# A change to a kernel

A Trainium2 kernel in raw Bass. Each change is traced through the code before it is run; then its result is given, and at the end why.

## The inputs

From the reference program:

~~~python
D_MODEL = 2048
BATCH = 1
SEQ = 256
DEPTH = 1
SSM_WIDTH = D_MODEL // 2
SSM_GROUP = 16
SSM_GROUPS = SSM_WIDTH // SSM_GROUP
SSM_STATE = 64
DT_MIN = 0.001
DT_MAX = 0.1
ATTN_HEADS = 8
HEAD_DIM = 128
ATTN_WIDTH = ATTN_HEADS * HEAD_DIM
MOBA_BLOCK = 256
MOBA_TOPK = 3
Q_BLOCK = 128
REL_BUCKETS = 32
REL_MAX_DIST = 128
D_FF = 4 * D_MODEL
N_MOD = 6
EPS = 1e-6
NEG_INF = -1e30
IN_WIDTH = SSM_WIDTH + 3 * ATTN_WIDTH + 2 * D_MODEL
D_RNN = 2048
N_RNN_BLOCKS = 8
RNN_BLOCK = D_RNN // N_RNN_BLOCKS
CONV_WIDTH = 4
LRU_C = 8.0
N_Q_HEADS = 32
N_KV_HEADS = 4
HEAD_DIM_2 = 64
Q_GROUP = N_Q_HEADS // N_KV_HEADS
WINDOW = 128
ATTN_BLOCK = 128
ROPE_THETA = 10000.0
D_FF_2 = 4 * D_MODEL
RMS_EPS = 1e-6
NEG_INF_2 = -1e30
IN_SPLITS = (D_RNN, D_RNN, N_Q_HEADS * HEAD_DIM_2, N_KV_HEADS * HEAD_DIM_2, N_KV_HEADS * HEAD_DIM_2, D_MODEL, D_MODEL)
IN_OFFSETS = tuple(int(o) for o in np.cumsum(IN_SPLITS)[:-1])
D_IN = int(sum(IN_SPLITS))
_drawn_inputs = setup_inputs
def setup_inputs(seed=0):
    out = dict(first_inputs(seed))
    for name, value in second_inputs(seed + 1).items():
        if name != "x":
            out[name + "_2"] = value
    return out
def setup_inputs(seed=0):
    import zlib
    import numpy as np
    out = dict(_drawn_inputs(seed))
    spreads = {}
    factors = {'rel_bias': 2.681,
     'norm_mix_g': 8.0,
     'ssm_a_re': 64.0,
     'ssm_a_im': 64.0,
     'ssm_log_dt': 64.0,
     'ssm_b_re': 64.0,
     'ssm_b_im': 64.0,
     'ssm_c_re': 64.0,
     'ssm_c_im': 64.0,
     'b_glu': 35.349,
     'norm_mlp_g': 5.078,
     'b_rg_a_2': 61.472,
     'b_rg_x_2': 8.0,
     'attn_sinks_2': 4.004,
     'conv_b_2': 3.519}
    for name, (base, spread) in spreads.items():
        noise = np.random.default_rng([zlib.crc32(name.encode()), seed]).standard_normal(out[name].shape)
        drawn = base * np.exp(spread * noise) if base else spread * noise
        out[name] = __import__('jax').numpy.asarray(drawn.astype(out[name].dtype))
    for name, factor in factors.items():
        out[name] = (out[name] * factor).astype(out[name].dtype)
    return out
~~~

## The kernel

This version passes the check below. Parts that the changes do not touch are left out, as marked.

~~~python
from contextlib import ExitStack
import math
import numpy as np
import concourse.bass as bass
from concourse import mybir
from concourse.alu_op_type import AluOpType as ALU
F32 = mybir.dt.float32
F32R = mybir.dt.float32r
I32 = mybir.dt.int32
ACT = mybir.ActivationFunctionType
AX = mybir.AxisListType.X
P = 128
T = 256
# ... lines 14 to 19 left out
NADA = 64
STAGES = 8
# ... lines 22 to 30 stand in the diff
MAGIC = 12582912.0
TWO_PI = 2.0 * math.pi
# ... lines 33 to 45 left out
def constants():
    ident = np.eye(P, dtype=np.float32)
# ... lines 48 to 56 left out
    part = np.zeros((P, 4), np.float32)
# ... lines 58 to 62 left out
    return {"c_ident": ident, "c_hot": hot, "c_neg": neg, "c_part": part, "c_flip": ident[::-1], "c_mask": mask, "c_same": np.tile(np.eye(32, dtype=np.float32), (4, 4)),
# ... lines 64 to 67 left out
    def one(self):
        self.n += 1
        return self.n
class Points:
    def __init__(self, sem, *names):
        self.sem = sem
        self.value = {name: i + 1 for i, name in enumerate(names)}
    def at(self, name):
        return self.sem, self.value[name]
# ... lines 77 to 89 left out
    def __init__(self, name, i, first, units, nk, operand, ready, freed, by_token=False):
        self.name, self.i, self.first, self.units, self.nk = name, i, first, units, nk
# ... lines 92 to 116 left out
def program(nc, ctx, I, out, scr_x, scr_b):
    def sb(name, shape, dt=F32):
        return ctx.enter_context(nc.sbuf_tensor(name, shape, dt))
    def sem(name):
        return ctx.enter_context(nc.semaphore(name))
# ... lines 122 to 125 left out
    with nc.sbuf_tensor("RF", [P, 16384], F32) as RF:
        pass
    R = sb("R", [P, 16384], F32R)
    F = sb("F", [P, 24576])
    ident = sb("ident", [P, P])
    ones = sb("ones", [P, P])
    cols = sb("cols", [P, 480])
    mod = sb("mod", [P, 96])
    der = sb("der", [P, 16, 16])
    part = sb("part", [P, 4])
# ... lines 136 to 138 left out
    aacc = sb("aacc", [P, 1024])
    PS = ctx.enter_context(nc.psum_tensor("PS", [P, 8, 512], F32))
    def fv(off, n):
        return F[:, off:off + n]
    def f3(off, k, n=T):
        return F[:, off:off + k * n].rearrange("p (k n) -> p k n", k=k)
    w2 = lambda n: I[n].rearrange("o a b -> (o a) b")
    rows = lambda n: I[n].rearrange("o (k p) -> (o k) p", p=P)
# ... lines 147 to 158 stand in the diff
    ct = F[:, CT:CT + 2048].rearrange("p (c f s) -> p c f s", c=2, f=8)
    ffr = F[:, FFR:FFR + 2048].rearrange("p (r n) -> p r n", r=2)
    C_C, C_G1, C_BADA = 0, 16, 32
    C_GM, C_GF, C_SD, C_BG = 128, 144, 160, 168
    C_PRE, C_POST, C_MPRE, C_MPOST, C_LAM = 176, 192, 208, 224, 240
    C_CW, C_CB, C_BA, C_BX = 256, 320, 336, 352
# ... lines 165 to 167 left out
    cact, A1, A2, hbg, spc, hba, hbx, eps = (dcol(i) for i in range(8))
    th_c, lam9, lam10, lamz, lamz2, lamq, eps2, gfp = dcol(8), dcol(9), dcol(10), dcol(11), dcol(12), dcol(13), dcol(14, 1), dcol(15)
# ... lines 170 to 173 left out
    mag, ec, es, fr, fi = (pv(i) for i in range(5))
    dt_, th_, a_, b_, c_, d_, g_ = (pv(i) for i in range(5, 12))
    ec2, es2, ar, ai, mag2, fr2, fi2 = dt_, th_, a_, b_, c_, d_, g_
# ... lines 177 to 181 left out
    ALONE = 6
    sv_of = lambda m: sv_[m % 2 if m < ALONE else m % 4]
# ... lines 184 to 190 stand in the diff
    ct2 = [x.rearrange("p (f s) -> p f s", f=8) for x in ct2_]
    xh_ = [RF[:, 10240:11264], RF[:, 11264:12288], *ct2_]
# ... lines 193 to 202 left out
    ss2, r1 = fv(8960, 256), fv(8704, 256)
# ... lines 204 to 221 left out
    acc_done, row_done, acc_folded = sem("acc_done"), sem("row_done"), sem("acc_folded")
    c_in, small_in, x_in, hot_in, bc_in, bias_in, rope_in = (sem(n) for n in (
        "c_in", "small_in", "x_in", "hot_in", "bc_in", "bias_in", "rope_in"))
    x2_in = [sem(f"x2_in{p}") for p in range(4)]
    x_saved, bias_saved, out_saved = sem("x_saved"), sem("bias_saved"), sem("out_saved")
# ... lines 227 to 235 stand in the diff
    c_masked, b_made, m_turned, m_copied = sem("c_masked"), sem("b_made"), sem("m_turned"), sem("m_copied")
    row_copied, row_turned, modrow, acc_turned, modacc = (sem(n) for n in (
        "row_copied", "row_turned", "modrow", "acc_turned", "modacc"))
    n1_scaled, n1_hi, h_ready = sem("n1_scaled"), sem("n1_hi"), sem("h_ready")
# ... lines 240 to 351 left out
    for x in panels:
        if x.two_sums:
            x.bank = 4 * (x.i % 2)
        elif x.name in ("o", "conv") or x.name == "ff2" and x.i < 12:
            x.bank = 2 * (x.i % 4)
        elif x.name in ("KV", "Q"):
            x.bank = 4
        elif x.name == "ff2":
            x.bank = 2 * (x.i % 2)
        else:
            x.bank = 2 * (order[id(x)] % 2)
    def passed(name, i):
# ... lines 364 to 380 stand in the diff
            if x.units < 8 or x.name in ("glu", "ps", "pa"):
                return n, 7
            if 2 <= x.ids.index(n) < 5 and (x.name != "ff1" or x.i > 1):
# ... lines 384 to 386 left out
    resume, closes = 0, []
# ... lines 388 to 402 left out
    TICKS += range(len(TAKEN), NW)
    def prepared(n):
        if n < 0:
            return [at_ada[n + NADA]] + [at_unit[i] for i in EARLY.get(n + NADA, ())]
        if n < len(TAKEN):
            return []
# ... lines 409 to 417 stand in the diff
        return PS[:, ((2, 3, 5) if k < 8 else (5, 6, 7))[k % 8 % 3], 0:T]
    pair = lambda i, a, b: {i: fv(a, 1024), i + 1: fv(b, 1024)}
    tables, outputs = pair(RAWN, E0, E0 + 1024), pair(RAWN + 2, CT, CT + 1024)
    more = ((0, NXN, tables, None), (NXN, NWIDE, {**tables, **outputs}, (x_copied, 8)), (NWIDE, NSTART, outputs, (x_copied, 8)),
            (at_unit[97], at_unit[440], pair(RAWN, V, V + 1024), (y_done, 16)))
    def time_of(j):
        return next((t for t in more if t[0] <= j < t[1]), None)
    place_of, latest = [], [-1] * STAGES
    for j in range(len(units)):
# ... lines 427 to 434 left out
    def words(j):
        i = slot(j)
        return raw[:, i, :] if i < RAWN else time_of(j)[2][i]
    def before(j):
        return users[slot(j)][nth[j] - 1] if nth[j] else None
    def consumed(j):
        kind, n = units[j][0], units[j][1]
# ... lines 442 to 446 left out
    def sync_program():
        for j, (kind, n, nk, src) in enumerate(units):
# ... lines 449 to 452 left out
            sp.dma_start(words(j).rearrange("p (k n) -> p k n", k=nk), src).then_inc(raw_in[slot(j)], 16)
# ... lines 454 to 456 left out
                sp.dma_start(out[0, i * P:(i + 1) * P, q * 512:q * 512 + 512], Xt[:, i, q * 512:q * 512 + 512]).then_inc(out_saved, 16)
        sp.wait_ge(out_saved, 128)
# ... lines 459 to 466 stand in the diff
            if free[b] is not None:
                pe.wait_ge(*free[b])
        def condition():
            pe.wait_ge(c_in, 32)
            pe.transpose(PS[:, 6, 0:16], S0[0:16, :], ident[0:16, 0:16]).then_inc(p_once.sem, 1)
        def columns():
            pe.wait_ge(small_in, 16 * 18)
            pe.wait_ge(*v_once.at("ldt"))
            for i, (S, n) in enumerate(((S0, 128), (S1, 128), (S2, 112), (S3, 96))):
                t = pe.transpose(PS[:, 7, i * 128:i * 128 + n], S[0:n, :], ident[0:n, 0:n])
            t.then_inc(p_once.sem, 1)
        def bias():
# ... lines 479 to 485 stand in the diff
            for f2 in range(8):
                bank = 4 + f2 % 3
                if f2 >= 3:
                    pe.wait_ge(x_copied, f2 - 2)
                for i in range(2):
                    for j in range(2):
                        kt = 2 * f2 + j
# ... lines 493 to 497 left out
        def stats(point, src, made, read, bank=4):
            pe.wait_ge(*made)
            pe.wait_ge(*v_once.at("ones"))
            wait_bank(bank)
            pe.matmul(PS[:, bank, 0:T], ones[:, :], src, start=True, stop=True).then_inc(p_once.sem, 1)
            free[bank] = read
        def stats_by_tile(point, ahead, first, read):
            pe.wait_ge(n_sum, ahead)
            pe.wait_ge(*v_once.at("ones"))
# ... lines 507 to 513 left out
        def x_sums():
            pe.wait_ge(*v_once.at("ones"))
            wait_bank(4)
            for p in range(4):
                pe.wait_ge(sq_done, p + 1)
                for m in range(4):
                    t = pe.matmul(PS[:, 4, 0:T], ones[:, :], fv(9216 + m * T, T), start=(p + m == 0), stop=(p == m == 3))
                t.then_inc(sq_used, 1)
                yield
# ... lines 523 to 556 stand in the diff
                t = pe.matmul(PS[:, bank, j:j + 1], a[:, j * P:j * P + P], ones[:, 0:1], start=True, stop=True)
            t.then_inc(acc_turned, 1)
            free[bank] = (modacc, g + 1)
            yield
# ... lines 561 to 567 stand in the diff
            free[bank] = (modacc, g + 1)
            yield
        def b_turn():
            pe.wait_ge(bc_in, 32)
            wait_bank(5)
            wait_bank(6)
            by_p = bnat.rearrange("r (m q) -> r m q", q=16)
            for q in range(16):
# ... lines 576 to 597 stand in the diff
                pe.wait_ge(c_masked, ci + 1)
                for half in range(2):
                    wait_bank(5 + half)
                    for j in range(4):
                        t = pe.transpose(PS[:, 5 + half, j * P:j * P + P], ct[:, ci, 4 * half + j, :], ident[:, :])
                    t.then_inc(m_turned, 1)
# ... lines 604 to 608 left out
            pe.wait_ge(m_copied, 12)
# ... lines 610 to 616 left out
            t.then_inc(m_turned, 1)
# ... lines 618 to 631 left out
        def ssm():
            pe.wait_ge(m_copied, 8)
# ... lines 634 to 687 left out
        def head(hd):
# ... lines 689 to 706 left out
            pe.matmul(PS[:, ba, 128:256], vn[:, 1, vh], pt[:, 256:384], start=False, stop=True,
                      skip_group_check=True).then_inc(av_done, 1)
# ... lines 709 to 727 left out
        def pair(pr):
# ... lines 729 to 734 left out
            hs = [slice(64 * x, 64 * x + 64) for x in range(2)]
# ... lines 736 to 756 left out
            for x in range(2):
                t = pe.matmul(PS[hs[x], ba[0], 128:256], fv(VN + 256 + kv * 64, 64), pt[:, 384 * x + 256:384 * x + 384], start=False, stop=True,
                              skip_group_check=True)
# ... lines 760 to 864 left out
        def side(n):
# ... lines 866 to 870 left out
            if n == -NADA + 25:
                bias()
            if n == X_SUMS:
                new.append(x_sums())
            if n == B_TURN:
# ... lines 876 to 890 stand in the diff
                new.append(bias_tiles())
            new += [head(hd) for hd in range(8) if n == HEAD_TICK[hd]]
            new += [turn_merged(*m) for m in merges(n)]
            if n == end_of["w_out", 3]:
                stats_by_tile("stat2", SQ_RES1 + 3, 0, a_once.at("std2"))
# ... lines 896 to 924 left out
    def vector_program():
        v = vec
        def setup():
            for k in range(4):
# ... lines 929 to 934 stand in the diff
            v.wait_ge(*a_once.at("th"))
            v.scalar_tensor_tensor(cact, th_c, 1.0, PS[:, 6, 0:16], ALU.add, ALU.mult).then_inc(v_own, 1)
            v.wait_ge(v_own, vt.one())
            v.tensor_scalar(cact, cact, 0.5, None, ALU.mult).then_inc(v_once.sem, 1)
# ... lines 939 to 942 left out
        def angles():
            v.wait_ge(*a_once.at("dt"))
# ... lines 945 to 947 left out
            v.wait_ge(*a_once.at("sin"))
            one_less_two_squares(ec).then_inc(v_once.sem, 1)
# ... lines 950 to 955 stand in the diff
            v.tensor_scalar(k, x, 1.0 / TWO_PI, MAGIC, ALU.mult, ALU.add).then_inc(v_own, 1)
# ... lines 957 to 967 left out
        def inverse(std):
            v.wait_ge(*a_once.at(std))
            v.reciprocal(rstd[:, :], rstd[:, :]).then_inc(v_once.sem, 1)
        def parameters():
# ... lines 972 to 976 left out
            v.wait_ge(*a_once.at("mag"))
            v.tensor_tensor(a_, mag, ec, ALU.mult).then_inc(v_own, 1)
# ... lines 979 to 981 left out
            v.tensor_tensor(b_, mag, es, ALU.mult).then_inc(v_own, 1)
# ... lines 983 to 1020 left out
            v.tensor_tensor(fi2, fi, ar, ALU.mult).then_inc(v_own, 1)
            v.wait_ge(v_own, vt.one())
            v.tensor_tensor(fi2, mag2, fi2, ALU.add).then_inc(v_own, 1)
            v.wait_ge(v_own, vt.one())
            v.tensor_tensor(mag2, mag, mag, ALU.mult).then_inc(v_once.sem, 1)
# ... lines 1026 to 1029 left out
        def softplus():
            lam = col(C_LAM)
            v.tensor_scalar(lam9, lam, -1.0, None, ALU.mult).then_inc(v_own, 1)
            v.wait_ge(v_own, vt.one())
            v.tensor_tensor(lam10, lam9, lam, ALU.min).then_inc(v_once.sem, 1)
            for i in range(3):
                yield
            v.wait_ge(*a_once.at("lam"))
# ... lines 1038 to 1053 left out
            v.tensor_scalar(lam9, lam9, 0.0, None, ALU.max).then_inc(v_own, 1)
            v.wait_ge(v_own, vt.one())
# ... lines 1056 to 1088 stand in the diff
                for s in range(2):
                    t = v.tensor_scalar(spread[:, ci, :, s, :], csr[:, ci, :].rearrange("p (f n) -> p f n", f=8),
                                        part[:, 1 + s:2 + s], 1.0 if ci == 0 else -1.0, ALU.mult, ALU.mult)
# ... lines 1092 to 1095 left out
            bc = lambda x: x.unsqueeze(2).broadcast_to([P, 32, 32])
# ... lines 1097 to 1100 left out
            v.wait_ge(m_copied, 12)
            v.wait_ge(m_turned, 13)
            v.tensor_tensor(t0, c1, bc(ai), ALU.mult)
            v.tensor_tensor(n0, c0, bc(ar), ALU.mult).then_inc(v_own, 1)
            made = vt.one()
            yield
            v.wait_ge(v_own, made)
            v.tensor_tensor(n0, n0, t0, ALU.add)
            yield
            v.tensor_tensor(t1, c0, bc(ai), ALU.mult)
            v.tensor_tensor(n1, c1, bc(ar), ALU.mult).then_inc(v_own, 1)
            made = vt.one()
            yield
            v.wait_ge(v_own, made)
            v.tensor_tensor(n1, n1, t1, ALU.subtract).then_inc(v_once.sem, 1)
# ... lines 1116 to 1123 stand in the diff
            v.wait_ge(*v_once.at("rstd1"))
            v.wait_ge(*a_once.at("b"))
            for n in range(10):
                if n > 1:
                    k = 8 * q + n - 2
                    v.wait_ge(n1_hi, k + 1)
                    v.scalar_tensor_tensor(h.lo(k), tile(k), mod[:, k:k + 1], h.hi(k).bitcast(F32),
                                           ALU.add, ALU.subtract).then_inc(h_ready, 1)
                if n < 8:
                    k = 8 * q + n
                    if n > 2:
                        v.wait_ge(h_ready, k - 2)
                    v.scalar_tensor_tensor(tile(k), X3[:, k, :], A1[:, k:k + 1], rstd1, ALU.mult, ALU.mult).then_inc(n1_scaled, 1)
                if n == 9:
                    yield
# ... lines 1139 to 1153 stand in the diff
            v.wait_ge(y_done, 16)
# ... lines 1155 to 1161 stand in the diff
            yield
            yield
            v.wait_ge(acc_turned, g + 1)
            for q in range(4):
                rows_, sums = slice(32 * q, 32 * q + 32), PS[32 * q:32 * q + 32, bank, 0:32].rearrange("p (k b) -> p b k", b=4)
                t = v.tensor_tensor(mod[rows_, o:o + 8], sums[:, q, :], cols[rows_, C_BADA + o:C_BADA + o + 8], ALU.add)
            t.then_inc(modacc, 1)
        def ssm():
            for i in range(16):
# ... lines 1171 to 1188 left out
                v.tensor_tensor(bu[:, :, 1, :], bu[:, :, 1, :], z[:, :, 1, :], ALU.subtract).then_inc(v_own, 1)
# ... lines 1190 to 1219 left out
        def head(hd):
# ... lines 1221 to 1245 left out
            v.tensor_tensor(ya.lo(hd), PS[:, ba, 0:256], ya.hi(hd).bitcast(F32), ALU.subtract).then_inc(ya_ready, 1)
        def glu(p, x):
# ... lines 1248 to 1252 left out
            for half in range(2):
# ... lines 1254 to 1257 left out
                if half or p:
                    v.wait_ge(glu_v, 2 * p + half)
# ... lines 1260 to 1265 left out
            v.scalar_tensor_tensor(ys.lo(4 * p, 4), full, 0.5, ys.hi(4 * p, 4).bitcast(F32), ALU.mult, ALU.subtract).then_inc(ys_ready, 1)
            yield
        def banks(x):
            return PS[:, x.bank:x.bank + 2, :].rearrange("p a n -> p (a n)")
        def both_halves(x):
# ... lines 1271 to 1278 stand in the diff
                if i == 0:
                    v.wait_ge(h_ready, 16)
                    v.wait_ge(x_saved, 16)
                v.wait_ge(*a_once.at("part%d" % (2 + i)))
# ... lines 1283 to 1291 left out
        def gate2(x, off, off1, done, made, op, n0):
# ... lines 1293 to 1295 left out
            v.wait_ge(made, 4)
# ... lines 1297 to 1302 left out
            v.scalar_tensor_tensor(op.lo(4 * x.i, 4), turned_bank(x.i), 0.5, op.hi(4 * x.i, 4).bitcast(F32), ALU.mult, ALU.subtract).then_inc(mg_ready, 1)
# ... lines 1304 to 1383 left out
        def rope_tables():
            two = lambda a: a.rearrange("p (j n) -> p j n", j=2)
# ... lines 1386 to 1540 left out
        def rope(x):
# ... lines 1542 to 1563 left out
        def pair(pr):
# ... lines 1565 to 1587 left out
            two = lambda a: a.rearrange("p (a b) -> p a b", a=2)
# ... lines 1589 to 1679 left out
        def finale():
# ... lines 1681 to 1685 left out
            v.wait_ge(*a_once.at("stdf"))
# ... lines 1687 to 1691 left out
            for q in range(4):
                v.wait_ge(*((f_scaled, q + 1) if q < 3 else (o3_scaled, 1)))
                for i in range(2):
                    c = slice(q * 512, q * 512 + 512)
                    og = Ot[:, i, c] if q < 3 else og3[:, i, :]
# ... lines 1697 to 1716 stand in the diff
                v.scalar_tensor_tensor(a, r, cact[:, kt:kt + 1], a, ALU.mult, ALU.add).then_inc(acc_done, 1)
        def main(n):
            if n == -NADA:
                setup()
            for j in prepared(n):
                kind, i = units[j][0], units[j][1]
                if kind == "acc":
                    partial_sum(i, j)
                elif kind == "w":
                    v.wait_ge(hi_done, i + 1)
                    v.tensor_tensor(wlo[:, i % SPN, :], words(j), whi[:, i % SPN, :].bitcast(F32), ALU.subtract).then_inc(lo_done, 1)
        def side(n):
# ... lines 1729 to 1731 left out
            if n == -NADA + 10:
                angles()
            if n == -NADA + 13:
                new.append(parameters())
# ... lines 1736 to 1750 stand in the diff
                new.append(ssm())
            new += [gelu(ft) for ft in range(8) if n == phase_tick(13 + 8 * ft)]
# ... lines 1753 to 1808 left out
    def scalar_program():
        a = act
        def setup():
            a.dma_start(ident[:, :], I["c_ident"]).then_inc(c_in, 16)
# ... lines 1813 to 1818 stand in the diff
            a.activation(th_c, PS[:, 6, 0:16], ACT.Tanh, scale=0.5).then_inc(a_once.sem, 1)
        def columns():
            a.wait_ge(*p_once.at("cols"))
            for i, n in enumerate((128, 128, 112, 96)):
                t = a.copy(cols[:, i * 128:i * 128 + n], PS[:, 7, i * 128:i * 128 + n])
            t.then_inc(a_once.sem, 1)
            a.wait_ge(*a_once.at("cols"))
            a.activation(dt_, col(C_LD, 32), ACT.Exp).then_inc(a_once.sem, 1)
            a.wait_ge(*v_once.at("mag_arg"))
            a.activation(mag, a_, ACT.Exp).then_inc(a_once.sem, 1)
            a.wait_ge(*v_once.at("angle"))
            a.activation(es, th_, ACT.Sin)
            a.activation(ec, th_, ACT.Sin, scale=0.5).then_inc(a_once.sem, 1)
        def x_copies():
            for f2 in range(8):
                a.wait_ge(x_turned, f2 + 1)
# ... lines 1835 to 1842 stand in the diff
                    a.wait_ge(sq_used, p)
                a.activation(fv(9216, 1024), fv(XT + p * 1024, 1024), ACT.Square).then_inc(sq_done, 1)
                yield
                yield
        def b_copy():
# ... lines 1848 to 1854 stand in the diff
                yield
                yield
        def bias_save():
            a.wait_ge(*v_once.at("bias"))
            a.dma_start(scr_b, negr[0:8, :]).then_inc(bias_saved, 16)
        def x_save():
            a.wait_ge(x_copied, 8)
            a.dma_start(scr_x, fv(XT, 4096)).then_inc(x_saved, 16)
        def deviation(point):
            made = {"std1": (sq_used, 4), "std2": p_once.at("stat2"), "std4": p_once.at("stat4")}[point]
            a.wait_ge(*made)
            a.activation(rstd[:, :], PS[:, 4, 0:T], ACT.Sqrt, scale=1.0 / D, bias=eps[:, 0:1]).then_inc(a_once.sem, 1)
        def lambda_exp():
            yield
            a.wait_ge(*v_once.at("lam"))
# ... lines 1870 to 1893 stand in the diff
                for half in range(2):
                    n += 1
                    a.wait_ge(m_turned, n)
                    a.copy(ct[:, ci, 4 * half:4 * half + 4, :], PS[:, 5 + half, :].rearrange("p (a n) -> p a n", a=4)).then_inc(m_copied, 1)
# ... lines 1898 to 1900 left out
            a.wait_ge(m_turned, 13)
            a.copy(fv(SW, 256), PS[:, 6, 0:256]).then_inc(m_copied, 1)
        def norm1(q):
            for n in range(8):
                k = 8 * q + n
                a.wait_ge(n1_scaled, k + 1)
                a.activation(h.hi(k), norm_tile(k), ACT.Identity, bias=mod[:, k:k + 1]).then_inc(n1_hi, 1)
# ... lines 1908 to 1910 left out
        def copied(x, dst, done):
            a.wait_ge(*passed(x.name, x.i))
            a.copy(dst, banks(x)).then_inc(done, 1)
# ... lines 1914 to 2049 left out
        def convolve(x):
# ... lines 2051 to 2062 left out
            for m in range(4):
                k = 4 * p + m
                t = a.activation(xc3[:, k, :], full[:, m * T:m * T + T], ACT.Identity, scale=cols[:, C_CW + 48 + k:C_CW + 49 + k],
                                 bias=cols[:, C_CB + k:C_CB + k + 1])
# ... lines 2067 to 2186 left out
        def turned_x():
            for j in range(8):
                i, q = j % 2, j // 2
                a.wait_ge(f_turned, j + 1)
                a.copy(Xt[:, i, q * 512:q * 512 + 512], PS[:, 4 + j % 4, :]).then_inc(f_copied, 1)
# ... lines 2192 to 2198 left out
        def finale():
            a.wait_ge(*v_once.at("ms"))
            a.activation(rsf, rsf, ACT.Sqrt, scale=1.0 / D, bias=eps[:, 0:1]).then_inc(a_once.sem, 1)
        def main(n):
            if n == -NADA:
                setup()
            for j in prepared(n):
                if units[j][0] == "w":
# ... lines 2207 to 2210 left out
                    a.activation(whi[:, i % SPN, :], words(j), ACT.Copy).then_inc(hi_done, 1)
        def side(n):
# ... lines 2213 to 2223 left out
            if n == NEARLY + 1:
                x_save()
            if n == SOFTPLUS_TICK:
# ... lines 2227 to 2235 stand in the diff
            if n in NORM1:
                new.append(norm1(NORM1.index(n)))
# ... lines 2238 to 2511 left out
~~~

## The check

Each version is built for the chip and then run in the instruction-level simulator with its race detector on. The run must end, and the outputs must be finite and agree with the reference within bounds. A version can fail by a data race, a semaphore race, a deadlock, NaN or inf, wrong values, a read of memory that it has not written, or a refusal by the build. The simulator fills memory that was never written with NaN and refuses most reads of bytes that still belong to an earlier tile. The race detector takes semaphore waits and drains, with what follows from them, as order. Queue order serves between TensorE's matmuls and transposes, except in the row-tile case below; on another engine it does not order a compute instruction's write after an earlier compute instruction's read, whatever the distance. It also counts as data races, when nothing orders them, two engines on one PSUM bank and 32-partition quadrant, reads included; two matmuls from different row tiles of one tiling mode into one bank and quadrant; and two Pool instructions in which different Q7 cores both read or both write the same 16 partitions, the cores being counted from each operand's start partition. A wait on an engine's compute instruction covers its earlier compute instructions. Most reads of SBUF or PSUM bytes last written under another tensor's name are refused, padding included.

## Change 1, to the kernel above

~~~diff
--- before.py
+++ after.py
@@ -22,9 +22,10 @@
 ADAP = ((20, 0), (78, 16), (84, 21), (101, 29), (185, 96), (207, 96), (300, 128))
 LAG = 2
 HALF = 128
-NEARLY = 19
-TAKEN = {37 + n * 26 // 15: n for n in range(16)}
-EARLY = {a - 3: (n,) for a, n in TAKEN.items()} | {61 + n: (16 + n,) for n in range(3)}
+NTAKEN = 17
+NEARLY = NTAKEN + 3
+TAKEN = {33: 0} | {36 + n * 27 // (NTAKEN - 1): n + 1 for n in range(NTAKEN - 1)}
+EARLY = {31: (0,)} | {a - 3: (n,) for a, n in TAKEN.items() if n} | {61 + n: (NTAKEN + n,) for n in range(3)}
 NWIDE = 56
 NXN = 16
 SSM0 = 24
@@ -147,12 +148,13 @@
     XT, GA, GB, U, E0, STG, BB, SW, XN, LB, CT = 0, 0, 4096, 8192, 10240, 12288, 14336, 14336, 17408, 17408, 19456
     Q, K, V, BH, AW, GLT, XR, FFR = 10240, 12288, 14336, 16384, 18432, 20880, 10240, 0
     XC, Q2, KK, VN, ROT, GW, AWK2, GT, O = 0, 4096, 14336, 15360, 16384, 17408, 20480, 14336, 4096
+    X2 = 21504
     S0, S1, S2, S3 = (fv(STG + 128 * i, 128) for i in range(4))
     ldt = fv(STG + 512, 2)
     relb, hot, negr = fv(STG + 516, 8), fv(STG + 524, 384), fv(STG + 908, 384)
     xn = f3(XN, 2, D)
     csr = f3(BB + 1024, 2, 512)
-    bnat, bsr = fv(XN, 2048), F[:, BB:BB + 1024].rearrange("p (q c t) -> p q c t", q=16, c=2)
+    bnat, bsr = fv(X2, 2048), F[:, BB:BB + 1024].rearrange("p (q c t) -> p q c t", q=16, c=2)
     X3, u3, xr3, xc3, O3 = f3(XT, 16), f3(U, 8), f3(XR, 16), f3(XC, 16), f3(O, 16)
     q3, k3, bh, vn = f3(Q, 8), f3(K, 8), f3(BH, 8), f3(U, 2, 1024)
     lb = F[:, LB:LB + 2048].rearrange("p (c f s) -> p c f s", c=2, f=8)
@@ -184,7 +186,6 @@
     ptmp2 = quad(SW + 2560)
     ptmp16 = fv(16384, 1024).rearrange("p (k n) -> p k n", k=16)
     u_even, u_odd = (u3.rearrange("p f (c e) -> p f e c", e=2)[:, :, e, :] for e in range(2))
-    X2 = 21504
     turned32, folded, same = fv(X2, 1024), fv(X2 + 1024, 32), fv(X2 + 1056, P)
     lb2 = fv(X2, 2048).rearrange("p (c f s) -> p c f s", c=2, f=8)
     ct2_ = [fv(X2 + 2048, 1024), RF[:, 15360:16384]]
@@ -227,9 +228,9 @@
     v_own, a_own, g_own = sem("v_own"), sem("a_own"), sem("g_own")
     vt, at, gt_ = Tally(), Tally(), Tally()
     v_once = Points(sem("v_once"), "ones", "eps", "eps2", "cact", "ldt", "mag_arg", "angle", "turn", "turn2", "f", "f2",
-                    "bias", "gfp", "rstd1", "ct2", "ga0", "ga1", "ga2", "A2", "rstd2", "angle2", "rope", "lam", "spc", "ss2", "rstd3", "r1", "y", "rstd4",
+                    "bias", "row0", "gfp", "rstd1", "ct2", "ga0", "ga1", "ga2", "A2", "rstd2", "angle2", "rope", "lam", "spc", "ss2", "rstd3", "r1", "y", "rstd4",
                     "rs4", "ms", "msr", "rstdf")
-    a_once = Points(sem("a_once"), "th", "cols", "dt", "mag", "sin", "std1", "b", "part0", "part1", "part2", "part3", "part4", "std2", "sin2", "lam", "std3", "std3b",
+    a_once = Points(sem("a_once"), "th", "cols", "dt", "mag", "sin", "b", "std1", "part0", "part1", "part2", "part3", "part4", "std2", "sin2", "lam", "std3", "std3b",
                     "std4", "stdf")
     p_once = Points(sem("p_once"), "c", "cols", "b", "bias", "stat2", "stat3", "stat3b", "stat4", "stat4b")
     x_turned, x_copied, sq_done, sq_used = sem("x_turned"), sem("x_copied"), sem("sq_done"), sem("sq_used")
@@ -364,17 +365,16 @@
         return unit_done, end_of[name, i] + 1
     wada = w2("w_ada")
     units = []
-    acc_groups = [(1, 0), (1, 1), (2, 0), (2, 1), (3, 0), (3, 1), (4, 0), (4, 1), (5, 0), (5, 1)]
+    acc_groups = [(2, 0), (2, 1), (3, 0), (3, 1), (4, 0), (4, 1), (5, 0), (5, 1)]
     def ada_src(g, q, kt):
         return wada[kt * P:(kt + 1) * P, g * D + q * 1024:g * D + q * 1024 + 1024].rearrange("p (k n) -> p k n", k=1)
     def weight_unit(n):
         return "w", n, 4 if panel_of[n].nk == 4 else 2, unit_src[n]
     for a in range(NADA):
-        kt, q = a % 32 // 2, a // 32
-        units.append(("acc", 16 * q + kt, 1, ada_src(1, q, kt)) if a % 2 == 0 else ("row", 16 * q + kt, 1, ada_src(0, q, kt)))
+        units.append(("row", a, 1, ada_src(a % 2, a // 32, a % 32 // 2)))
         units += [weight_unit(n) for n in EARLY.get(a, ())]
     NSTART = len(units)
-    extra = [("acc", 32 + 16 * n + kt, 1, ada_src(g, q, kt)) for n, (g, q) in enumerate(acc_groups[2:]) for kt in range(16)]
+    extra = [("acc", 16 * n + kt, 1, ada_src(g, q, kt)) for n, (g, q) in enumerate(acc_groups) for kt in range(16)]
     def close_at(n):
         while True:
             x = panel_of[n]
@@ -409,9 +409,9 @@
         first = max(NSTART, at_unit[min(n - 1 + LOOK, NW - 1)] + 1)
         return range(first, at_unit[min(n + LOOK, NW - 1)] + 1)
     acc_tick = {units[j][1]: n for n in TICKS for j in prepared(n) if units[j][0] == "acc"}
-    close_tick = [-32, len(TAKEN)] + [n for n, bank in closes]
-    assert all(acc_tick[16 * g + 15] < close_tick[g] for g in range(2, 10))
-    close_bank = [4, 4] + [bank for n, bank in closes]
+    close_tick = [n for n, bank in closes]
+    assert all(acc_tick[16 * g + 15] < close_tick[g] for g in range(8))
+    close_bank = [bank for n, bank in closes]
     row_bank, row_close_bank = (0, 7), (2, 5)
     rstd1 = PS[:, 4, T:2 * T]
     def norm_tile(k):
@@ -459,8 +459,10 @@
         sp.wait_ge(x_saved, 16)
         sp.wait_ge(bias_saved, 16)
     X_TURN, COLUMNS, X_SUMS = -NADA + 6, -NADA + 10, -NADA + 12
-    B_TURN, MATRICES, MATRICES_C = -NADA + 24, -NADA + 40, len(TAKEN) + 4
-    ROW_CLOSE, NORM1 = [-32, len(TAKEN)], [-31, len(TAKEN) + 1]
+    B_TURN, MATRICES_C = -NADA + 11, len(TAKEN) + 2
+    MATRIX = (-NADA + 17, -NADA + 18, -NADA + 19, -NADA + 37)
+    MATRIX_TURN = (-NADA + 23, -NADA + 26, -NADA + 30, -NADA + 40)
+    ROW_CLOSE, NORM1 = [-33, len(TAKEN)], [-32, len(TAKEN) + 1]
     def tensor_program():
         free = {b: (h_ready, 8) if b in (2, 3) else None for b in range(8)}
         def wait_bank(b):
@@ -479,7 +481,7 @@
             pe.wait_ge(hot_in, 64)
             pe.wait_ge(*a_once.at("cols"))
             pe.matmul(PS[0:8, 7, 0:384], relb[0:32, :], hot[0:32, :], start=True, stop=True).then_inc(p_once.sem, 1)
-            free[7] = v_once.at("bias")
+            free[7] = v_once.at("row0")
         def x_turn():
             pe.wait_ge(x_in, 32)
             pe.wait_ge(*v_once.at("cact"))
@@ -523,34 +525,34 @@
                 yield
             free[4] = a_once.at("std1")
         def row_matmuls(n, j):
-            q, kt = n // 16, n % 16
+            q, g, kt = n // 32, n % 2, n % 32 // 2
             pe.wait_ge(*landed(j))
             if n == 0:
                 pe.wait_ge(*v_once.at("cact"))
-            if q and kt == 0:
+            if n == 32:
                 wait_bank(row_bank[1])
             for part in range(4):
                 o = 32 * part
-                t = pe.matmul(PS[o:o + 1, row_bank[q], 0:T], cact[:, kt:kt + 1], words(j)[:, part * T:part * T + T],
-                              start=(kt == 0), stop=(kt == 15))
+                t = pe.matmul(PS[o:o + 1, row_bank[q], g * T:g * T + T], cact[:, kt:kt + 1], words(j)[:, part * T:part * T + T],
+                              start=(n % 32 == 0), stop=(kt == 15), skip_group_check=True)
             t.then_inc(row_done, 1)
         def row_close(q):
             bank = row_close_bank[q]
             pe.wait_ge(row_copied, q + 1)
             if q:
                 wait_bank(bank)
-                wait_bank(bank + 1)
-            for j in range(8):
-                half, c = j % 2, j // 2
-                o = 32 * half
-                t = pe.matmul(PS[:, bank + half, c:c + 1], aacc[o:o + 1, c * P:c * P + P], ones[o:o + 1, 0:1], start=True, stop=True)
+            for g in range(2):
+                for c in range(2):
+                    o = 512 * q + T * g + P * c
+                    t = pe.matmul(PS[:, bank, 8 * g + 4 * c:8 * g + 4 * c + 4], aacc[:, o:o + P], ident[:, 0:P:32],
+                                  start=(g + c == 0), stop=True, skip_group_check=True)
             t.then_inc(row_turned, 1)
             if q:
                 for bank in (4, 5, 6, 7):
                     free[bank] = (h_ready, 16)
             yield
         def acc_close(g, bank):
-            a = fv(U + 1024 * g, 1024) if g < 2 else aacc[:, :]
+            a = aacc[:, :]
             pe.wait_ge(acc_done, 16 * g + 16)
             wait_bank(bank)
             for j in range(8):
@@ -561,7 +563,7 @@
         def acc_fold(g, bank):
             yield
             yield
-            pe.wait_ge(acc_folded, g - 2)
+            pe.wait_ge(acc_folded, g)
             pe.wait_ge(bias_in, 16 * 10)
             wait_bank(bank)
             pe.matmul(PS[:, bank, 0:32], same, folded, start=True, stop=True).then_inc(acc_turned, 1)
@@ -576,22 +578,15 @@
                 t = pe.transpose(PS[:, 5 + q // 8, q % 8 * 64:q % 8 * 64 + 64], by_p[0:64, :, q], ident[0:64, 0:64])
             t.then_inc(p_once.sem, 1)
             free[5] = free[6] = a_once.at("b")
-        def matrices():
-            for i in range(4):
-                yield
-            n = 0
-            for k in (2, 3, 0, 1):
-                xh = xh_[k].rearrange("p (f s) -> p f s", f=8)
-                pe.wait_ge(b_made, n // 2 + 1)
-                for half in range(2):
-                    wait_bank(5 + half)
-                    for j in range(4):
-                        t = pe.transpose(PS[:, 5 + half, j * P:j * P + P], xh[:, 4 * half + j, :], ident[:, :])
-                    t.then_inc(m_turned, 1)
-                    n += 1
-                    free[5 + half] = (m_copied, n)
-                    yield
-                yield
+        def matrix(m):
+            xh = xh_[(2, 3, 0, 1)[m]].rearrange("p (f s) -> p f s", f=8)
+            pe.wait_ge(b_made, m + 1)
+            for half in range(2):
+                wait_bank(5 + half)
+                for j in range(4):
+                    t = pe.transpose(PS[:, 5 + half, j * P:j * P + P], xh[:, 4 * half + j, :], ident[:, :])
+                t.then_inc(m_turned, 1)
+                free[5 + half] = (m_copied, 2 * m + half + 1)
         def matrices_c():
             n = 8
             for ci in range(2):
@@ -876,15 +871,15 @@
                 b_turn()
             if n == NORM1[0]:
                 free[5] = h_ready, 8
-            if n == MATRICES:
-                new.append(matrices())
-            if n == MATRICES_C + 1:
+            if n in MATRIX_TURN:
+                matrix(MATRIX_TURN.index(n))
+            if n == MATRICES_C + 2:
                 new.append(matrices_c())
             if n == SSM0:
                 new.append(ssm())
             for g, t in enumerate(close_tick):
                 if n == t:
-                    new.append((acc_close if g < 3 else acc_fold)(g, close_bank[g]))
+                    new.append((acc_fold if g else acc_close)(g, close_bank[g]))
             if n in ROW_CLOSE:
                 new.append(row_close(ROW_CLOSE.index(n)))
             if n == end_of["k", 0] + 2:
@@ -929,6 +924,7 @@
                 t = v.memset(xh_[k], 0.0)
             t.then_inc(v_own, 1)
             vt.one()
+            v.memset(PS[:, row_bank[0], :], 0.0)
             v.memset(ones[:, :], 1.0).then_inc(v_once.sem, 1)
             v.memset(eps, 1e-6).then_inc(v_once.sem, 1)
             v.memset(eps2, 1e-12).then_inc(v_once.sem, 1)
@@ -950,6 +946,8 @@
         def bias():
             v.wait_ge(*p_once.at("bias"))
             v.tensor_tensor(negr[0:8, :], PS[0:8, 7, 0:384], negr[0:8, :], ALU.add).then_inc(v_once.sem, 1)
+            v.wait_ge(*v_once.at("bias"))
+            v.memset(PS[:, row_bank[1], :], 0.0).then_inc(v_once.sem, 1)
             v.tensor_tensor(gfp, gfc, col(C_PRE), ALU.mult).then_inc(v_once.sem, 1)
         def reduce_angle(x, k):
             v.wait_ge(v_own, vt.one())
@@ -1056,33 +1054,30 @@
             v.scalar_tensor_tensor(lam9, lamq, 2.0, lam9, ALU.mult, ALU.add).then_inc(v_own, 1)
             v.wait_ge(v_own, vt.one())
             v.tensor_scalar(spc, lam9, -4.0, None, ALU.mult).then_inc(v_once.sem, 1)
-        def matrices():
+        def matrix(n):
+            k = (2, 3, 0, 1)[n]
             m_ = fv(18432, 1024).rearrange("p (c t q) -> p c t q", c=2, t=32)
             bc = lambda x: x.unsqueeze(2).broadcast_to([P, 32, 16])
             bre, bim = (bsr[:, :, i, :].rearrange("p q t -> p t q") for i in range(2))
-            v.wait_ge(*a_once.at("b"))
-            v.wait_ge(x_copied, 8)
-            v.wait_ge(*v_once.at("f2"))
-            for n, k in enumerate((2, 3, 0, 1)):
-                a, b, op = ((bre, bim, ALU.subtract), (bim, bre, ALU.add))[k % 2]
-                if n:
-                    v.wait_ge(b_made, n)
-                cr, cm = (fr, fi) if k < 2 else (fr2, fi2)
-                xh = xh_[k].rearrange("p (t s q) -> p t s q", t=32, s=2)
-                v.tensor_tensor(m_[:, 0], a, bc(cr), ALU.mult)
-                yield
-                v.tensor_tensor(m_[:, 1], b, bc(cm), ALU.mult).then_inc(v_own, 1)
-                made = vt.one()
-                yield
-                v.wait_ge(v_own, made)
-                for s in range(2):
-                    hs = slice(64 * s, 64 * s + 64)
-                    t = v.tensor_tensor(xh[hs, :, s, :], m_[hs, 0], m_[hs, 1], op)
-                t.then_inc(b_made, 1)
-                yield
+            a, b, op = ((bre, bim, ALU.subtract), (bim, bre, ALU.add))[k % 2]
+            if n == 0:
+                v.wait_ge(*a_once.at("b"))
+                v.wait_ge(x_copied, 8)
+                v.wait_ge(*v_once.at("f2"))
+            else:
+                v.wait_ge(b_made, n)
+            cr, cm = (fr, fi) if k < 2 else (fr2, fi2)
+            xh = xh_[k].rearrange("p (t s q) -> p t s q", t=32, s=2)
+            v.tensor_tensor(m_[:, 0], a, bc(cr), ALU.mult)
+            v.tensor_tensor(m_[:, 1], b, bc(cm), ALU.mult).then_inc(v_own, 1)
+            v.wait_ge(v_own, vt.one())
+            for s in range(2):
+                hs = slice(64 * s, 64 * s + 64)
+                t = v.tensor_tensor(xh[hs, :, s, :], m_[hs, 0], m_[hs, 1], op)
+            t.then_inc(b_made, 1)
         def matrices_c():
             spread = F[:, CT:CT + 2048].rearrange("p (c f s n) -> p c f s n", c=2, f=8, s=2)
-            v.wait_ge(row_done, 32)
+            v.wait_ge(row_done, 64)
             v.wait_ge(bc_in, 64)
             v.wait_ge(hot_in, 64)
             for ci in range(2):
@@ -1116,8 +1111,9 @@
         def norm1(q):
             s8 = slice(8 * q, 8 * q + 8)
             tile = norm_tile
-            v.wait_ge(modacc, q + 1)
             v.wait_ge(modrow, q + 1)
+            if q == 0:
+                v.wait_ge(m_copied, 6)
             v.scalar_tensor_tensor(A1[:, s8], mod[:, 16 + 8 * q:24 + 8 * q], 1.0, cols[:, C_G1 + 8 * q:C_G1 + 8 * q + 8],
                                    ALU.add, ALU.mult).then_inc(v_own, 1)
             v.wait_ge(v_own, vt.one())
@@ -1139,15 +1135,20 @@
         def factor1():
             v.wait_ge(*a_once.at("std1"))
             v.reciprocal(rstd1, rstd[:, :]).then_inc(v_once.sem, 1)
-        def modulation(kind, g):
-            o = 8 * g if kind == "row" else acc_groups[g][0] * 16 + acc_groups[g][1] * 8
-            two = lambda a: a.rearrange("p (h c) -> p h c", h=2)
-            b = row_close_bank[g] if kind == "row" else close_bank[g]
-            sums = PS[:, b:b + 2, 0:4] if kind == "row" else two(PS[:, b, 0:8])
-            yield
-            v.wait_ge(*((row_turned, g + 1) if kind == "row" else (acc_turned, g + 1)))
-            v.tensor_tensor(two(mod[:, o:o + 8]), sums, two(cols[:, C_BADA + o:C_BADA + o + 8]),
-                            ALU.add).then_inc(modrow if kind == "row" else modacc, 1)
+        def rows_added(q):
+            yield
+            v.wait_ge(row_turned, q + 1)
+            for g in range(2):
+                o = 16 * g + 8 * q
+                by_part = lambda a: a.rearrange("p (r c) -> p r c", r=4)
+                sums = PS[:, row_close_bank[q], 8 * g:8 * g + 8].rearrange("p (c r) -> p r c", c=2)
+                t = v.tensor_tensor(by_part(mod[:, o:o + 8]), sums, by_part(cols[:, C_BADA + o:C_BADA + o + 8]), ALU.add)
+            t.then_inc(modrow, 1)
+        def modulation(g):
+            o = acc_groups[g][0] * 16 + acc_groups[g][1] * 8
+            yield
+            v.wait_ge(acc_turned, g + 1)
+            v.tensor_tensor(mod[:, o:o + 8], PS[:, close_bank[g], 0:8], cols[:, C_BADA + o:C_BADA + o + 8], ALU.add).then_inc(modacc, 1)
         def folding(g):
             o = acc_groups[g][0] * 16 + acc_groups[g][1] * 8
             bank = close_bank[g]
@@ -1155,7 +1156,7 @@
             v.wait_ge(acc_done, 16 * g + 16)
             v.transpose(turned32, aacc[:, :]).then_inc(v_own, 1)
             v.wait_ge(v_own, vt.one())
-            if g > 3:
+            if g > 1:
                 v.wait_ge(acc_turned, g)
             v.tensor_reduce(folded, turned32.rearrange("p (b c) -> p b c", c=32), AX, ALU.add).then_inc(acc_folded, 1)
             yield
@@ -1271,8 +1272,6 @@
             i = x.i
             v.wait_ge(*passed(x.name, i))
             if x.name == "u":
-                if i == 0:
-                    v.wait_ge(acc_turned, 2)
                 v.wait_ge(*a_once.at("part%d" % i))
                 v.tensor_tensor(fv(U + 1024 * i, 1024), banks(x), half_sum(i), ALU.add).then_inc(evac_v["u"], 1)
             else:
@@ -1697,20 +1696,16 @@
                     v.scalar_tensor_tensor(Xt[:, i, c], og, rsf[:, i:i + 1], Xt[:, i, c], ALU.mult, ALU.add).then_inc(f_out, 1)
         def partial_sum(idx, j):
             g, kt = idx // 16, idx % 16
-            a = fv(U + 1024 * g, 1024) if g < 2 else aacc[:, :]
+            a = aacc[:, :]
             r = words(j)
             v.wait_ge(*landed(j))
             if kt == 0:
                 if g == 0:
-                    v.wait_ge(*v_once.at("cact"))
+                    v.wait_ge(row_turned, 2)
                 elif g == 1:
-                    v.wait_ge(sq_used, 4)
-                elif g == 2:
-                    v.wait_ge(row_turned, 2)
-                elif g == 3:
-                    v.wait_ge(acc_turned, 3)
+                    v.wait_ge(acc_turned, 1)
                 else:
-                    v.wait_ge(acc_folded, g - 3)
+                    v.wait_ge(acc_folded, g - 1)
                 v.tensor_scalar(a, r, cact[:, 0:1], None, ALU.mult).then_inc(acc_done, 1)
             else:
                 v.wait_ge(acc_done, idx)
@@ -1736,15 +1731,15 @@
             if n == -NADA + 28:
                 bias()
                 factor1()
-            if n == MATRICES:
-                new.append(matrices())
+            if n in MATRIX:
+                matrix(MATRIX.index(n))
             if n == MATRICES_C:
                 new.append(matrices_c())
             for g, t in enumerate(close_tick):
                 if n == t:
-                    new.append(modulation("acc", g) if g < 3 else folding(g))
+                    new.append(folding(g) if g else modulation(g))
             if n in ROW_CLOSE:
-                new.append(modulation("row", ROW_CLOSE.index(n)))
+                new.append(rows_added(ROW_CLOSE.index(n)))
             if n in NORM1:
                 new.append(norm1(NORM1.index(n)))
             if n == SSM0:
@@ -1813,6 +1808,8 @@
             a.dma_start(S0[0:16, :], rows("c")).then_inc(c_in, 16)
             for i in range(2):
                 a.dma_start(xn[:, i, :], I["x"][0, i * P:(i + 1) * P, :]).then_inc(x_in, 16)
+            for i, name in enumerate(("ssm_b_re", "ssm_b_im")):
+                a.dma_start(bnat[32 * i:32 * i + 32, :], I[name].rearrange("o (t s) n p -> (o t) (s n p)", s=2)).then_inc(bc_in, 16)
             a.wait_ge(*v_once.at("eps"))
             a.activation(der[:, 14, 1:2], eps[:, 0:1], ACT.Tanh)
             a.wait_ge(*p_once.at("c"))
@@ -1835,8 +1832,6 @@
                 a.copy(fv(XT + f2 * 512, 512), PS[:, 4 + f2 % 3, :]).then_inc(x_copied, 1)
                 if f2 % 2:
                     yield
-            for i, name in enumerate(("ssm_b_re", "ssm_b_im")):
-                a.dma_start(bnat[32 * i:32 * i + 32, :], I[name].rearrange("o (t s) n p -> (o t) (s n p)", s=2)).then_inc(bc_in, 16)
             a.wait_ge(x_copied, 8)
             for p in range(4):
                 if p:
@@ -1848,7 +1843,6 @@
             a.wait_ge(*p_once.at("b"))
             a.copy(fv(BB, 1024), PS[:, 5:7, :].rearrange("p a n -> p (a n)")).then_inc(a_once.sem, 1)
         def c_loads():
-            a.wait_ge(m_turned, 8)
             for i, name in enumerate(("ssm_c_re", "ssm_c_im")):
                 a.dma_start(csr[:, i, :].rearrange("q (f n) -> q f n", f=8),
                             I[name].rearrange("o (f g) p n -> (o g p) f n", g=8)).then_inc(bc_in, 16)
@@ -1870,24 +1864,13 @@
             a.activation(lam10, lam10, ACT.Exp).then_inc(a_once.sem, 1)
             warm_sqrt()
         def row_copy(q):
-            a.wait_ge(row_done, 16 * q + 16)
-            if q:
-                a.wait_ge(row_turned, q)
-            for part in range(4):
-                o = part // 2 * 32
-                t = a.copy(aacc[o:o + 1, part % 2 * T:part % 2 * T + T], PS[32 * part:32 * part + 1, row_bank[q], 0:T])
-            t.then_inc(row_copied, 1)
-        def matrices():
-            for i in range(4):
-                yield
-            n = 0
-            for m, ci in ((lb2, 0), (lb2, 1), (lb, 0), (lb, 1)):
-                for half in range(2):
-                    n += 1
-                    a.wait_ge(m_turned, n)
-                    a.copy(m[:, ci, 4 * half:4 * half + 4, :], PS[:, 5 + half, :].rearrange("p (a n) -> p a n", a=4)).then_inc(m_copied, 1)
-                    yield
-                yield
+            a.wait_ge(row_done, 32 * q + 32)
+            a.copy(aacc[:, 512 * q:512 * q + 512], PS[:, row_bank[q], :]).then_inc(row_copied, 1)
+        def matrix(n):
+            m, ci = ((lb2, 0), (lb2, 1), (lb, 0), (lb, 1))[n]
+            for half in range(2):
+                a.wait_ge(m_turned, 2 * n + half + 1)
+                a.copy(m[:, ci, 4 * half:4 * half + 4, :], PS[:, 5 + half, :].rearrange("p (a n) -> p a n", a=4)).then_inc(m_copied, 1)
         def matrices_c():
             n = 8
             for ci in range(2):
@@ -2227,9 +2210,9 @@
                 new.append(lambda_exp())
             if n == X_SUMS + 8:
                 deviation("std1")
-            if n == MATRICES:
-                new.append(matrices())
-            if n == MATRICES_C + 1:
+            if n in MATRIX_TURN:
+                matrix(MATRIX_TURN.index(n))
+            if n == MATRICES_C + 2:
                 new.append(matrices_c())
             if n in (-33, -1):
                 row_copy(0 if n == -33 else 1)
~~~

### Trace

1. The diff, hunk by hunk.
- Constants: `NTAKEN = 17`, `NEARLY = 20`, new `TAKEN` and `EARLY`; `len(TAKEN)` is 17.
- `bnat` moves from `XN` to `X2` = 21504 (F words 21504..23551).
- `v_once` gains "row0" after "bias"; `a_once` puts "b" before "std1".
- `acc_groups` drops to 8; all 64 start units become "row" units; close lists shortened.
- Ticks: `B_TURN` -53, `MATRICES_C` 19, `MATRIX` (-47, -46, -45, -27), `MATRIX_TURN` (-41, -38, -34, -24), `ROW_CLOSE` [-33, 17], `NORM1` [-32, 18].
- PE: `free[7]` on "row0"; `row_matmuls` keeps two column groups in banks 0 and 7; `row_close` uses `ident[:, 0:P:32]` into banks 2 and 5; `matrix(m)` into banks 5 and 6.
- Vector: memsets of banks 0 and 7, `matrix(n)`, `rows_added`, renumbered `modacc`, `acc_turned` and `acc_folded` waits.
- Scalar: `bnat` loads move to setup; `c_loads` loses `a.wait_ge(m_turned, 8)`; `row_copy` reads whole banks; `matrix(n)` writes `lb2` and `lb`.

2. Row accumulation. Do two groups in one bank clash? The Trainium skill, "PSUM — Partial Sum Buffer", allows `first_mm` on only the first matmul of a bank and quadrant when the groups use disjoint columns.
- n=0: start, columns 0..255, one quadrant per `part`. This clears the bits of bank 0.
- n=1: columns 256..511, bits clear, so it overwrites. n=2 onward accumulates.
- n=32 repeats this in bank 7.
Nothing printed starts a matmul in bank 0 or bank 7 inside those windows, so the sums hold.

3. Memsets.
- Bank 0: the memset precedes "ones" and "cact" on Vector, and n=0 waits on "cact".
- Bank 7: `v.wait_ge(*v_once.at("bias"))` orders it after the read of `PS[0:8, 7]`. The scalar read in `columns` precedes it through "cols", the bias matmul and `p_once` "bias".
- `wait_bank(row_bank[1])` at n=32 waits on "row0", which is incremented at tick -36.
- Full-bank `row_copy` therefore reads zeros on the unused partitions.
- `v_once` order is "bias", "row0", "gfp", "rstd1", matching `bias()` followed by `factor1()`.

4. `row_close` indices. For q=0, o runs 0, 128, 256, 384. The output is out[m, r] = `aacc[32r, o+m]`, which is feature 256r+128c+m, so mod column 2r+c. `by_part` gives index 2r+c, and `sums` takes PSUM column 4c+r as [r, c]; the two agree. g=0 lands in mod 0..15 and g=1 in 16..31, the columns `norm1` reads. Only the first matmul starts, and the columns are disjoint. Each q has its own half of `aacc`, so the dropped `row_turned` wait is unneeded.

5. Renumbered waits, old g minus 2.
- `partial_sum` g=1 waits `acc_turned` 1, the close of g=0. g=2 waits `acc_folded` 1, from folding(1).
- `acc_fold(1)` waits `acc_folded` 1.
- folding(2) waits `acc_turned` 2 before rewriting `folded`.
These are consistent. `row_done` 64 now counts all row units. The u wait guarded accumulators in U that no longer exist. The absolute `modacc` waits in lines left out cannot be checked.

6. `bnat` against `lb2`, both at X2. `b_turn` reads `bnat`, then PE runs `matrix(0)` at -41. The scalar copy into `lb2` waits `m_turned` 1, which covers the earlier transposes. `bnat` rows 0..63 are written by the two setup loads before `by_p[0:64]` is read.

7. Banks 5 and 6.
- `b_turn` has `free[5]` and `free[6]` still None. It is ordered after the x copies only if `x_sums` (tick -52, `sq_done`) or another wait precedes it. It runs at -53, one tick earlier.
- `x_turn` uses bank 4+f2%3, so f2=7 writes bank 5 and f2=5 writes bank 6.
- Inside `x_turn` the last wait is f2=7: `x_copied` 5, covering copies f2=0..4.
- The copies of f2=5 (bank 6) and f2=7 (bank 5) are not covered by that wait.
- Before the change, `bc_in` 32 did not close this, since the loads were issued behind the copies without a wait, but `x_sums` had waited `sq_done` after `x_copied` 8.
- Lines 493 to 497, the end of `x_turn`, are left out. They may set `free`, so this stays open.

8. Matrices. Vector `matrix(0)` at -47 waits "b", `x_copied` 8 and "f2". `parameters()` is a generator started at -51, and its yields are left out; "f2" must be issued by -47. `m_` at 18432..19455 overlaps `xn` (read covered by `x_copied` 8) and the second half of `lb`.
- Scalar `matrix(3)` writes `lb[:, 1]` after `m_turned` 7, which follows `b_made` 4, the last read of `m_`.
- `matrix(2)` writes 17408..18431, clear of `m_`.
- Norm tiles in bank 5 wait `m_copied` 6, issued at -34.
- PE `matrix(3)` at -24 waits `h_ready` 8 for bank 5 and `m_copied` 6 for bank 6.
No cycle shows.

9. `bc_in`. Two `bnat` loads give 32, and two `csr` loads bring it to 64. PE waits `pe.wait_ge(bc_in, 32)`. Can the `csr` increments meet that wait? Before, `a.wait_ge(m_turned, 8)` placed the `csr` loads after PE's `b_turn`. That wait is removed.
- What remains is scalar program order. If `c_loads` comes after `b_copy`, its wait on `p_once` "b" follows `b_turn` and closes the question. Any later `m_turned` wait does the same.
- The call site (lines 2213 to 2223, or after 2238) is left out and is not changed by the diff.
- With the old `MATRICES` at -24, the removed wait could only be met after about tick -9, since scalar itself had to issue `m_copied` up to 6 first. `c_loads` therefore stands later than about tick -10.
- That is after scalar `matrix(3)` at -24, which waits `m_turned` 7 and 8.
The removed wait is implied by those waits. `csr` (15360..16383) is clear of `bsr` (14336..15359).

10. `a_once` order. "b" must now come before "std1". `deviation("std1")` runs at -44. `b_copy` is presumably tied to `B_TURN` = -53, but its call is left out. `b_copy` waits `p_once` "b", which sits in order after "cols" (-54) and before "bias" (-39). If `b_copy` is issued before the remaining x copies on scalar, any PE wait on `x_copied` 8 ahead of `b_turn`'s `p_once` "b" increment would cycle. `x_copies` yields four times from about -58, so it finishes near -54, ahead of `b_copy`.

11. Bank 2 in `row_close(0)` has no `wait_bank`, as nothing printed touches it before -33. Norm tiles in bank 2 are written after `v.wait_ge(modrow, 1)`, which orders them after the `rows_added` reads. For q=1, `wait_bank(5)` waits `m_copied` 7. `matrices_c` starts at 21 with `free` set to `h_ready` 16 at tick 17.

12. Weighing. Accumulation, indices and semaphore counts close on printed lines. The riskiest open access is `b_turn` writing banks 5 and 6 while scalar may still read the x tiles there (step 7). No printed line orders it, but the deciding lines at the end of `x_turn` are left out, and `wait_bank(5)` and `wait_bank(6)` are the lines that would close it. The riskiest fully printed access, the bank 7 memset, is closed by the "bias" wait and "row0". No fault is certain on the printed code, so the forecast is a pass, with a PSUM data race as the main alternative.

Verdict before the run: it passes the check (chance of passing: 52 in 100).

### Result

The version passed the check. It also gave the right result on a Trainium2 chip.

## Why change 1 passed

A near version failed with a data race:

~~~text
RaceCondition: Single-core race (core 0)
WRITE(PS) without proper synchronization with prior op READ(PS) which is DVE instruction #63, but this WRITE is only synchronized with DVE instructions through #60.
Prior Instruction I-22590 : DVE TensorTensor wait:S[p_once]>=4 out=[dt.float32@F_set+13196:[[24576, 8], [1, 384]]] in=[dt.float32@PS_set+3584:[[4096, 8], [1, 384]], dt.float32@F_set+13196:[[24576, 8], [1, 384]]] op=AluOpType.add  update:S[v_once]++1
Current Instruction I-22591 : DVE Memset out=[dt.float32@PS_set+3584:[[4096, 128], [1, 512]]] mode=Const constant=0  update:S[v_once]++1
~~~

From that version to this one:

~~~diff
--- before.py
+++ after.py
@@ -416,7 +416,5 @@
     rstd1 = PS[:, 4, T:2 * T]
     def norm_tile(k):
-        if k < 8:
-            return PS[:, 2 + k % 4 // 2, k % 2 * T:k % 2 * T + T]
-        return PS[:, (5, 6, 7)[k % 8 % 3], 0:T]
+        return PS[:, ((2, 3, 5) if k < 8 else (5, 6, 7))[k % 8 % 3], 0:T]
     pair = lambda i, a, b: {i: fv(a, 1024), i + 1: fv(b, 1024)}
     tables, outputs = pair(RAWN, E0, E0 + 1024), pair(RAWN + 2, CT, CT + 1024)
@@ -872,4 +870,6 @@
             if n == B_TURN:
                 b_turn()
+            if n == NORM1[0]:
+                free[5] = h_ready, 8
             if n in MATRIX_TURN:
                 matrix(MATRIX_TURN.index(n))
@@ -947,4 +947,5 @@
             v.wait_ge(*p_once.at("bias"))
             v.tensor_tensor(negr[0:8, :], PS[0:8, 7, 0:384], negr[0:8, :], ALU.add).then_inc(v_once.sem, 1)
+            v.wait_ge(*v_once.at("bias"))
             v.memset(PS[:, row_bank[1], :], 0.0).then_inc(v_once.sem, 1)
             v.tensor_tensor(gfp, gfc, col(C_PRE), ALU.mult).then_inc(v_once.sem, 1)
@@ -1112,4 +1113,6 @@
             tile = norm_tile
             v.wait_ge(modrow, q + 1)
+            if q == 0:
+                v.wait_ge(m_copied, 6)
             v.scalar_tensor_tensor(A1[:, s8], mod[:, 16 + 8 * q:24 + 8 * q], 1.0, cols[:, C_G1 + 8 * q:C_G1 + 8 * q + 8],
                                    ALU.add, ALU.mult).then_inc(v_own, 1)
~~~

The most exposed new access is `v.memset(PS[:, row_bank[1], :], 0.0)` in Vector's `bias()`. It zeroes bank 7 right after the `tensor_tensor` that reads `PS[0:8, 7, 0:384]`. The line between them, `v.wait_ge(*v_once.at("bias"))`, holds the memset until that read has completed.

The near version lacked this line, and the message names the pair. I-22590 reads `PS_set+3584` (7 × 512, bank 7) under `p_once>=4`, the "bias" point. I-22591 is the memset at the same address. The read is DVE instruction #63, and the write was synchronized only through #60.

The rule comes from the check and the message: outside TensorE, queue order does not order a compute instruction's write after an earlier compute instruction's read. The Trainium skill's "VectorE: DVE Perf Modes" reports stale data for an unguarded same-engine read after a write. It does not state the write-after-read case, so harm from the near version on a chip is not run.

Before the change the read had no Vector write to bank 7 directly behind it: the next printed writer of bank 7 was TensorE, held by `free[7] = v_once.at("bias")`. That entry is now "row0", the memset's own increment, so `wait_bank(row_bank[1])` at n = 32 follows both the read and the memset.

The trace in hindsight. Step 3 decided it, naming the "bias" wait whose absence fails the near version.

Step 9's "`c_loads` therefore stands later than about tick -10" does not follow from its reason. At one generator step per entry of `TICKS` from -24, the old scalar copy giving `m_copied` 6 falls at -17, and that is the bound. It still lies after -24, so the conclusion holds.

Step 7's "still None" was a guess about the unprinted end of `x_turn`. The race-free run shows `b_turn` is ordered after the x copies, likely through `free` set there. Step 10 is false in "`x_copies` yields four times": its `Square` loop yields eight times more, so only the copies end near -54. Its order of the copies before `b_copy` is not touched by that. Steps 5 (`modacc`), 8 ("f2"), 9 and 10 rested on left-out lines; the pass settles them.

To carry over. When a change adds a Vector memset of a PSUM bank behind a Vector read of that bank, check for a semaphore wait on the read between the two, since the race detector does not take queue order there. Check also that the bank's `free` entry for TensorE moves to the memset's increment.
